# A change to a kernel

A Trainium2 kernel in raw Bass. Each change is traced through the code before it is run; then its result is given, and at the end why.

## The inputs

From the reference program:

~~~python
D_MODEL = 1024
BATCH = 1
SEQ = 512
DEPTH = 1
D_RNN = 1280
N_RNN_BLOCKS = 10
RNN_BLOCK = D_RNN // N_RNN_BLOCKS
RNN_CONV_WIDTH = 4
LRU_C = 8.0
N_HEADS = 8
HEAD_DIM = 128
D_ATTN = N_HEADS * HEAD_DIM
Q_BLOCK = 128
D_FF = 3 * D_MODEL
FFN_CONV_WIDTH = 3
RMS_EPS = 1e-6
SPLIT_SIZES = (D_RNN, D_RNN, D_ATTN, D_ATTN, D_ATTN, N_HEADS, 2 * D_MODEL)
D_IN = sum(SPLIT_SIZES)
N_MOD = 6
kernel_name = "hybrid_rglru_fox_convffn_adaln"
_drawn_inputs = setup_inputs
def setup_inputs(seed: int = 0) -> dict:
    key = jax.random.key(seed)
    ks = iter(jax.random.split(key, 40))
    nrm = lambda shape, s: jax.random.normal(next(ks), shape, jnp.float32) * s
    L = DEPTH
    a0 = jax.random.uniform(next(ks), (L, D_RNN), jnp.float32, 0.9, 0.999)
    return {
        "x": nrm((BATCH, SEQ, D_MODEL), 1.0),
        "c": nrm((BATCH, D_MODEL), 1.0),
        "w_ada": nrm((L, D_MODEL, N_MOD * D_MODEL), D_MODEL ** -0.5),
        "b_ada": nrm((L, N_MOD * D_MODEL), 0.01),
        "g_norm1": 1.0 + nrm((L, D_MODEL), 0.02),
        "w_in": nrm((L, D_MODEL, D_IN), D_MODEL ** -0.5),
        "w_rnn_conv": nrm((L, RNN_CONV_WIDTH, D_RNN), RNN_CONV_WIDTH ** -0.5),
        "b_rnn_conv": nrm((L, D_RNN), 0.01),
        "w_lru_a": nrm((L, N_RNN_BLOCKS, RNN_BLOCK, RNN_BLOCK), RNN_BLOCK ** -0.5),
        "b_lru_a": nrm((L, D_RNN), 0.01),
        "w_lru_i": nrm((L, N_RNN_BLOCKS, RNN_BLOCK, RNN_BLOCK), RNN_BLOCK ** -0.5),
        "b_lru_i": nrm((L, D_RNN), 0.01),
        "lru_lambda": jnp.log(a0) - jnp.log1p(-a0),
        "b_fgate": 3.0 + nrm((L, N_HEADS), 0.1),
        "w_proj_rnn": nrm((L, D_RNN, D_MODEL), D_RNN ** -0.5),
        "w_proj_attn": nrm((L, D_ATTN, D_MODEL), D_ATTN ** -0.5),
        "w_out": nrm((L, D_MODEL, D_MODEL), D_MODEL ** -0.5),
        "g_norm2": 1.0 + nrm((L, D_MODEL), 0.02),
        "w_ffn_up": nrm((L, D_MODEL, 2 * D_FF), D_MODEL ** -0.5),
        "w_ffn_conv": nrm((L, FFN_CONV_WIDTH, D_FF), FFN_CONV_WIDTH ** -0.5),
        "b_ffn_conv": nrm((L, D_FF), 0.01),
        "w_ffn_down": nrm((L, D_FF, D_MODEL), D_FF ** -0.5),
        "w_ada_final": nrm((D_MODEL, 2 * D_MODEL), D_MODEL ** -0.5),
        "b_ada_final": nrm((2 * D_MODEL,), 0.01),
        "g_final": 1.0 + nrm((D_MODEL,), 0.02),
    }
def setup_inputs(seed=0):
    import zlib
    import numpy as np
    out = dict(_drawn_inputs(seed))
    spreads = {}
    factors = {'b_ada': 3.691,
     'g_norm1': 5.088,
     'b_rnn_conv': 8.0,
     'b_lru_a': 35.389,
     'b_lru_i': 31.582,
     'b_fgate': 64.0,
     'g_norm2': 4.952,
     'b_ffn_conv': 37.322,
     'b_ada_final': 5.46,
     'g_final': 9.714}
    for name, (base, spread) in spreads.items():
        noise = np.random.default_rng([zlib.crc32(name.encode()), seed]).standard_normal(out[name].shape)
        drawn = base * np.exp(spread * noise) if base else spread * noise
        out[name] = __import__('jax').numpy.asarray(drawn.astype(out[name].dtype))
    for name, factor in factors.items():
        out[name] = (out[name] * factor).astype(out[name].dtype)
    return out
~~~

## The kernel

This version passes the check below. Parts that the changes do not touch are left out, as marked.

~~~python
import concourse.bass as bass
from concourse import mybir
from contextlib import ExitStack
FP32 = mybir.dt.float32
F32R = mybir.dt.float32r
BF16 = mybir.dt.bfloat16
ACT = mybir.ActivationFunctionType
ALU = mybir.AluOpType
AX_X = mybir.AxisListType.X
ds = bass.ds
P = 128
T = 512
NB = T // P
D = 1024
KD = D // P
DR = 1280
NR = DR // P
H = 8
DFF = 3 * D
NF = DFF // P
EPS = 1e-6
LRU_C = 8.0
MASKED = -1e30
RING = 2
ARENA_KB = 206
COL_XR, COL_GR = 0, DR
COL_Q = 2 * DR
COL_K, COL_V = COL_Q + D, COL_Q + 2 * D
COL_FL = COL_Q + 3 * D
COL_MR = COL_FL + H
COL_MA = COL_MR + D
C_RNN = 0
C_MIX = C_RNN + NR
C_ATT = C_MIX + 2 * KD
C_PRA = C_ATT + 4 * H // 2
C_OUT = C_PRA + KD // 2
C_UP = C_OUT + KD // 2
C_DOWN = C_UP + NF
C_END = C_DOWN + NF // 2
V_BADA = 0
V_G1 = V_BADA + 5 * KD
V_CW = V_G1 + KD
V_ROWS_A = V_CW + 4 * NR
V_CB = V_ROWS_A
V_BA, V_BI, V_LAM = V_CB + NR, V_CB + 2 * NR, V_CB + 3 * NR
V_G2 = V_LAM + NR
V_ROWS_B = V_G2 + KD
V_FW = V_ROWS_B
V_FB = V_FW + 3 * NF
V_END = V_FB + NF
M_SH1, M_SC1, M_GT1, M_SH2, M_SC2 = (KD * v for v in range(5))
N_COLS, N_START = 10, 4
def hybrid_block(nc, x, c, w_ada, b_ada, g_norm1, w_in, w_rnn_conv, b_rnn_conv, w_lru_a, b_lru_a,
# ... lines 54 to 57 left out
    with ctx:
        def sem(name):
            return ctx.enter_context(nc.semaphore(name))
        KB = 1024
        base = -(-nc.sbuf_base // 32) * 32
        ctx.enter_context(nc.sbuf_tensor("arena", [P, ARENA_KB * KB // 4], FP32))
        def at(name, kb, shape, dtype=FP32):
            return nc.alloc_sbuf_tensor_at(name, shape, dtype, offset=base + int(kb * KB))
        HI, LO = 0, 1
        h = at("h", 0, [P, 2, KD, T], F32R)
        wsplit = at("wsplit", 32, [P, RING, 2, 2048], F32R)
        wraw = at("wraw", 64, [P, RING, 2048])
# ... lines 70 to 130 left out
        def cols(a, n):
            return small[:, a:a + n]
# ... lines 133 to 138 left out
        lam_a, lam_e, lam_t, lam_u, lam_p = (cols(56 + NR * j, NR) for j in range(5))
        sp_m8, sp_m16, sp_p8 = (cols(106 + NR * j, NR) for j in range(3))
# ... lines 141 to 144 left out
        ps = ctx.enter_context(nc.psum_tensor("ps", [P, 8, T], FP32))
        xT_dram = nc.dram_tensor("xT_dram", [P, KD, T], FP32).ap()
        nF_dram = nc.dram_tensor("nF_dram", [H, T], FP32).ap()
        w_in_v = w_in[0].rearrange("(k p) n -> p k n", p=P)
# ... lines 149 to 173 left out
        w_hi = sem("w_hi")
        w_lo = sem("w_lo")
# ... lines 176 to 183 left out
        lam_step = sem("lam_step")
        lam_exp = sem("lam_exp")
# ... lines 186 to 192 left out
        xT_copied = sem("xT_copied")
# ... lines 194 to 197 left out
        ada_part = sem("ada_part")
# ... lines 199 to 210 left out
        exp_done = sem("exp_done")
# ... lines 212 to 276 left out
        def landed(c0, i=0, stride=2):
            return 16 * (c0 // 2 + 1) + 8 * stride * i
        def whole(c0, i=0, stride=2):
            return c0 + RING + 1 + stride * i
        def first(c0, i=0, stride=2):
            return c0 + 1 - (2 * KD if c0 >= C_ATT - 4 else 0) + stride * i
        def wait_from(eng, s, value):
            if not isinstance(value, int) or value > 0:
                eng.wait_ge(s, value)
        S_AT = [(2, 0), (4, 0), (2, P), (3, 0)]
        S_ORDER = (0, 2, 3, 1)
        S_READY = (2, 2, 3, 4)
        P_AT = [0, P, 3 * P, 6 * P]
        PT_EVAC = [(5, 0, 4 * P, 0), (6, 0, 4 * P, 4 * P), (4, 2 * P, 2 * P, 8 * P)]
        PT_AT = {0: (5, 0, 0), 1: (6, 0, 4 * P), 3: (6, 3 * P, 7 * P), 2: (4, 2 * P, 8 * P)}
        SCALE = float(P) ** -0.5
        block = ctx.enter_context(nc.Block())
        @block.sync
        def _(sp):
            def load(c0, i, src, k, n, stride=2):
                s = c0 % 2
                sp.wait_ge(w_lo, c0 + 1 + stride * i)
                sp.dma_start(wraw[:, s, 0:k * n].rearrange("p (k n) -> p k n", k=k), src)\
                  .then_inc(w_loaded[s], 16)
            def load_ada(idx, src):
                for s in range(2):
                    sp.wait_ge(ada_part, 8 * idx + 4 * s - 20)
                    sp.dma_start(ada_raw[:, s], src[:, 4 * s:4 * s + 4, :]).then_inc(ada_loaded[s], 16)
            def cols_of(v, col, n):
                return v[:, :, ds(col, n)]
            def load_first(n):
                if n >= 6:
                    sp.wait_ge(ada_mm, 1)
                sp.dma_start(ada_first[:, n % 6],
                             cols_of(w_ada_v, T * (n // 2), T)[:, 4 * (n % 2):4 * (n % 2) + 4, :])\
                  .then_inc(ada_first_loaded[n], 16)
            sp.dma_start(ccol, c[0].rearrange("(k p) -> p k", p=P), allow_slow_non_contiguous=True)\
              .then_inc(c_loaded, 16)
            load_first(0)
            load_first(1)
            for b in range(NB):
                sp.dma_start(x_nat[:, b], x_v[:, b]).then_inc(x_loaded[b], 16)
            for n in range(2, 6):
                load_first(n)
            load(C_RNN, 0, cols_of(w_in_v, COL_XR, 256), KD, 256)
            load_first(6)
            load_first(7)
            load(C_RNN + 1, 0, cols_of(w_in_v, COL_GR, 256), KD, 256)
            def load_lru(blocks):
                sp.dma_start(lru_raw[:, 0], w_la_v[:, blocks, :]).then_inc(lru_loaded, 16)
                sp.dma_start(lru_raw[:, 1], w_li_v[:, blocks, :]).then_inc(lru_loaded, 16)
            sp.wait_ge(ada_mm, 2)
            load_lru(ds(0, 2))
            with sp.Fori(1, NR // 2) as i:
                load(C_RNN, i, cols_of(w_in_v, COL_XR + 256 * i, 256), KD, 256)
                load(C_RNN + 1, i, cols_of(w_in_v, COL_GR + 256 * i, 256), KD, 256)
                sp.wait_ge(lru_lo, 1 + i)
# ... lines 334 to 342 left out
            def load_nF(i4):
                row = nF_dram.rearrange("(a h) t -> a (h t)", a=1)[:, ds(i4 * (T // 2), 2 * T)]
                sp.dma_start(nFb[:, :, :].rearrange("p h t -> p (h t)"), row.broadcast_to([P, 2 * T]))\
                  .then_inc(nF_loaded, 16)
# ... lines 347 to 369 left out
            def load_up(i):
                load(C_UP, i, cols_of(w_up_v, 256 * i, 256), KD, 256)
                load(C_UP + 1, i, cols_of(w_up_v, DFF + 256 * i, 256), KD, 256)
# ... lines 373 to 395 left out
        def _(pool):
            pool.memset(ident[:, :], 0.0).then_inc(consts, 1)
            pool.memset(maskb[:, :], 0.0).then_inc(consts, 1)
            pool.wait_ge(consts, 2)
            pool.affine_select(out=ident[:, :], in_=ident[:, :], compare_op=ALU.not_equal, fill=1.0,
                               base=0, pattern=[[-1, P]], channel_multiplier=1).then_inc(consts, 1)
            pool.affine_select(out=maskb[:, :], in_=maskb[:, :], compare_op=ALU.is_ge, fill=MASKED,
                               base=0, pattern=[[-1, P]], channel_multiplier=1).then_inc(consts, 1)
            pool.wait_ge(consts, 4)
            pool.tensor_copy(identb[:, :], ident[:, :]).then_inc(consts, 1)
            pool.memset(ones[:, :], 1.0).then_inc(consts, 1)
            pool.memset(onesrow[:, :], 1.0).then_inc(consts, 1)
            with pool.Fori(0, NR // 2) as i:
                for t in range(2):
                    pool.wait_ge(sig_done, 4 * i + t + 1)
                    pool.wait_ge(conv_tap, 6 * i + 3 * t + 3)
                    pool.tensor_tensor(ig[:, t], ig[:, t], xc[:, t], ALU.mult).then_inc(ix_done, 1)
                for t in range(2):
                    pool.wait_ge(gelu_done, 2 * i + t + 1)
                    pool.wait_ge(scan_done, 2 * i + t + 1)
                    pool.tensor_tensor(gl[:, t], gl[:, t], th[:, t], ALU.mult).then_inc(y_done, 1)
            for n in range(2 * NB - 1):
                b, cs = n // 2, slice(T * (n % 2), T * (n % 2) + T)
                pool.wait_ge(o_mul, n + 1)
                pool.tensor_tensor(o_nat[:, b, cs], o_nat[:, b, cs], bc[:, 1, cs], ALU.add).then_inc(o_add, 1)
        @block.scalar
        def _(ae):
            def hi(c0, i=0, n=2048, stride=2):
                s = c0 % 2
                ae.wait_ge(w_loaded[s], landed(c0, i, stride))
                ae.wait_ge(w_used, c0 + 1 + stride * i)
                ae.activation(wsplit[:, s, HI, 0:n], wraw[:, s, 0:n], ACT.Copy).then_inc(w_hi, 1)
            def rows(a, r0, src, n):
                ae.dma_start(vrows[r0:r0 + n, a], src).then_inc(vec_loaded, 16)
            def as_rows(v):
                return v.rearrange("(r p) -> r p", p=P)
# ... lines 432 to 442 left out
            rows(2, V_FB - V_ROWS_B, as_rows(b_ffn_conv[0]), NF)
            ae.dma_start(fw[:, :, :], w_in_v[:, :, COL_FL:COL_FL + H]).then_inc(small_loaded, 16)
            ae.dma_start(bfg[:, :], b_fgate[0].rearrange("(h a) -> h a", a=1)).then_inc(small_loaded, 16)
            for b in range(NB):
# ... lines 447 to 449 left out
            for k in range(KD):
                ae.wait_ge(xT_mm, k + 1)
                ae.activation(xT_out[:, k], ps[:, 2 + k % 4, :], ACT.Copy).then_inc(xT_copied, 1)
            ae.wait_ge(xT_copied, KD)
            ae.dma_start(xT_dram, xT_out[:, :, :]).then_inc(xT_stored, 16)
            ae.wait_ge(ms1_mean, 1)
            ae.activation(rs1, ss1, ACT.Sqrt).then_inc(ms1_sqrt, 1)
            ae.wait_ge(lam_step, 1)
            ae.activation(lam_e, lam_a, ACT.Exp).then_inc(lam_exp, 1)
            ae.wait_ge(small_loaded, 32)
            ae.activation(fws[:, HI].rearrange("p k h -> p (k h)"),
# ... lines 461 to 467 left out
            def conv_first(i, t):
                wait_from(ae, xr_part, 4 * i + 2 * t - 2)
                wait_from(ae, ix_done, 2 * i + t - 1)
                if t == 0:
                    ae.wait_ge(tile0, first(C_RNN, i))
                else:
                    ae.wait_ge(w_used, whole(C_RNN, i))
                ae.activation(xc[:, t], ps[:, t, :], ACT.Identity,
                              scale=vec[:, ds(V_CW + 3 * NR + t + 2 * i, 1)],
                              bias=vec[:, ds(V_CB + t + 2 * i, 1)]).then_inc(conv0, 1)
            def lru_high(i):
                ae.wait_ge(lru_loaded, 32 + 32 * i)
                wait_from(ae, gate_mm, 4 * i)
                ae.activation(lru_w[:, HI].rearrange("p a n d -> p (a n d)"),
                              lru_raw[:, :].rearrange("p a n d -> p (a n d)"), ACT.Copy)\
                  .then_inc(lru_hi, 1)
            def gates_first(i):
                wait_from(ae, y_part, 4 * i)
                for t in range(2):
                    if t == 0:
                        ae.wait_ge(tile0, first(C_RNN + 1, i))
                    else:
                        ae.wait_ge(w_used, whole(C_RNN + 1, i))
                    ae.activation(gl[:, t], ps[:, 2 + t, :], ACT.Gelu_apprx_tanh).then_inc(gelu_done, 1)
                ae.wait_ge(gate_mm, 4 * i + 4)
# ... lines 493 to 498 left out
            def gates_exp(i, pair=(0, 1)):
                for t in pair:
                    ae.wait_ge(sig_done, 4 * i + 3 + t)
                    for dst, col, fn in ((av, sp_m8, ACT.Exp), (ev, sp_m16, ACT.Exp), (th, sp_p8, ACT.Tanh)):
                        ae.activation(dst[:, t], rg[:, t], fn, scale=col[:, ds(2 * i + t, 1)])\
                          .then_inc(exp_done, 1)
            def gates_sqrt(i):
                for t in range(2):
                    ae.wait_ge(q_done, 2 * i + t + 1)
                    ae.activation(ev[:, t], ev[:, t], ACT.Sqrt).then_inc(sqrt_done, 1)
            def rnn_step(i, inner=True):
                if inner:
                    hi(C_RNN + 1, i)
                    gates_first(i - 1)
                conv_first(i, 0)
                if inner:
                    gates_exp(i - 1)
                conv_first(i, 1)
                hi(C_RNN + 2, i)
                lru_high(i)
                if inner:
                    gates_sqrt(i - 1)
            rnn_step(0, inner=False)
            with ae.Fori(1, NR // 2) as i:
                rnn_step(i)
            def branch_gate(j, c0, i=0):
                ae.wait_ge(w_used, whole(c0, i))
                ae.activation(merged_a[:, j], ps[:, 0 if c0 != C_MIX + 1 else 1, :], ACT.Sigmoid)\
                  .then_inc(sigr_done, 1)
            i = NR // 2 - 1
            hi(C_MIX + 1, 0, KD * P)
            gates_first(i)
            gates_exp(i, (0,))
# ... lines 532 to 547 left out
            def qk_hi(i, t, which):
                c0 = C_ATT + which
                if t == 0:
                    ae.wait_ge(tile0, first(c0, i, 4))
                else:
                    ae.wait_ge(w_used, whole(c0, i, 4))
                ae.activation(qk[:, t, which, HI], ps[:, t, :], ACT.Copy,
                              scale=SCALE if which == 0 else 1.0).then_inc(att_hi, 1)
            def v_hi(i, half):
                if half == 0:
                    ae.wait_ge(tile0, first(C_ATT + 2, i, 4))
                else:
                    ae.wait_ge(w_used, whole(C_ATT + 2, i, 4))
                ae.activation(vh[:, HI, 2 * half:2 * half + 2].rearrange("p b d -> p (b d)"),
                              ps[:, half, :], ACT.Copy).then_inc(att_hi, 1)
            def gate_a(i, t):
                if t == 0:
                    ae.wait_ge(tile0, first(C_ATT - 1, i, 4))
                else:
                    ae.wait_ge(w_used, whole(C_ATT - 1, i, 4))
                ae.activation(sig_a[:, 2 * (i - 1) + t], ps[:, t, :], ACT.Sigmoid).then_inc(siga_done, 1)
            def exps(i, t):
                for turn, qb in enumerate(S_ORDER):
                    pr = prob[:, t, P_AT[qb]:P_AT[qb] + P * (qb + 1)]
                    ae.wait_ge(s_max, 8 * (i - 1) + 4 * t + turn + 1)
                    ae.activation(pr, pr, ACT.Exp, bias=nmx[:, t, qb:qb + 1],
                                  accum_out=psum_row[:, t, qb:qb + 1]).then_inc(p_exp, 1)
            def probs_hi(i, t):
                for g, (bank, a, n, to) in enumerate(PT_EVAC):
                    ae.wait_ge(t_mm, 6 * (i - 1) + 3 * t + g + 1)
                    ae.activation(pt[:, HI, to:to + n], ps[:, bank, a:a + n], ACT.Copy).then_inc(pt_hi, 1)
            def y_hi(i, t):
                ae.wait_ge(pv_mm, 2 * (i - 1) + t + 1)
                ae.activation(yatt[:, HI, 2 * (i - 1) + t], ps[:, 7, :], ACT.Copy).then_inc(ya_hi, 1)
            def att_step(i):
                hi(C_ATT, i, stride=4)
# ... lines 584 to 629 left out
            def x1_rows(half):
                for b in range(NB):
                    ae.wait_ge(x1n_mm, 4 * half + b + 1)
                    ae.activation(x1_nat[:, b, T * half:T * half + T], ps[:, 4 + b, :], ACT.Copy)\
                      .then_inc(x1n_done, 1)
# ... lines 635 to 657 left out
            def down_hi(c0, i=0):
                hi(c0, i)
                for u in range(2):
                    n = 2 * (c0 - C_DOWN) + u
                    ae.wait_ge(act_done, n + 1 + 4 * i)
                    ae.activation(act_s[:, 2 * (c0 % 2) + u, HI], act[:, n + 4 * i], ACT.Copy)\
                      .then_inc(act_hi, 1)
# ... lines 665 to 698 left out
        def _(ve):
            F = FP32
            def lo(c0, i=0, n=2048, stride=2):
                s = c0 % 2
                ve.wait_ge(w_hi, c0 + 1 + stride * i)
                ve.tensor_tensor(wsplit[:, s, LO, 0:n], wraw[:, s, 0:n],
                                 wsplit[:, s, HI, 0:n].bitcast(F), ALU.subtract).then_inc(w_lo, 1)
            def ada(idx):
                first_ones = isinstance(idx, int) and idx < N_START
                if not (first_ones and idx == 2):
                    ve.wait_ge(ada_mm, idx)
                for k in range(KD):
                    if first_ones:
                        if k % 4 == 0:
                            ve.wait_ge(ada_first_loaded[2 * idx + k // 4], 16)
                        w = ada_first[:, (2 * idx + k // 4) % 6, k % 4]
                    else:
                        if k % 4 == 0:
                            ve.wait_ge(ada_loaded[k // 4], 16 * (idx - N_START) + 16)
                        w = ada_raw[:, k // 4, k % 4]
                    if k == 0:
                        ve.tensor_scalar(ada_acc[:, :], w, cact[:, 0:1], None, ALU.mult)\
                          .then_inc(ada_part, 1)
                    else:
                        ve.wait_ge(ada_part, 8 * (idx - 2) + k)
                        ve.scalar_tensor_tensor(ada_acc[:, :], w, cact[:, k:k + 1], ada_acc[:, :],
                                                ALU.mult, ALU.add).then_inc(ada_part, 1)
            def ada_store(idx, bank=6):
                ve.wait_ge(ada_mm, idx + 1)
                ve.tensor_tensor(ada_diag[:, :].rearrange("p (j n) -> p j n", j=4),
                                 ps[:, bank, :].rearrange("p (j n) -> p j n", j=4),
                                 ident[:, :].rearrange("p (a n) -> p a n", a=1).broadcast_to([P, 4, P]),
                                 ALU.mult).then_inc(ada_pick, 1)
                ve.wait_ge(ada_pick, idx + 1)
                m = mod[:, ds(4 * idx, 4)]
                ve.tensor_reduce(m, ada_diag[:, :].rearrange("p (j n) -> p j n", j=4), AX_X, ALU.add)\
                  .then_inc(ada_sum, 1)
                ve.wait_ge(ada_sum, idx + 1)
                ve.tensor_tensor(m, m, vec[:, ds(V_BADA + 4 * idx, 4)], ALU.add).then_inc(ada_out, 1)
            def ada_store_row(idx):
                ve.wait_ge(ada_mm, idx + 1)
                row = bc[:, :, :].rearrange("p v d -> p (v d)")[:, ds(T * idx - T * N_COLS, T)]
                ve.tensor_tensor(row, ps[:, 6, :], row, ALU.add).then_inc(ada_out, 1)
# ... lines 742 to 749 left out
                  .then_inc(cact_row, 1)
            ve.wait_ge(ms1_sum, NB)
            ve.tensor_scalar(ss1, ss1, 1.0 / D, EPS, ALU.mult, ALU.add).then_inc(ms1_mean, 1)
            ve.wait_ge(ms1_sqrt, 1)
            ve.reciprocal(rs1, rs1).then_inc(rs1_done, 1)
            ve.wait_ge(rs1_done, 1)
            for b in range(NB):
                ve.tensor_scalar(diag1[:, P * b:P * b + P], ident[:, :], rs1[:, b:b + 1], None, ALU.mult)\
                  .then_inc(diag1_done, 1)
            ve.wait_ge(vec_mm, 1)
            ve.tensor_copy(vec[:, :], ps[:, 0, 0:V_END]).then_inc(vec_ok, 1)
            ve.wait_ge(vec_ok, 1)
            lam = vec[:, V_LAM:V_LAM + NR]
            ve.scalar_tensor_tensor(lam_a, lam, -1.0, lam, ALU.mult, ALU.min).then_inc(lam_step, 1)
            ada_store(0)
            ada(2)
            n = 1
            def lam_do(ins):
                nonlocal n
                ins.then_inc(lam_step, 1)
                n += 1
                ve.wait_ge(lam_step, n)
            ve.wait_ge(lam_exp, 1)
            lam_do(ve.tensor_scalar(lam_t, lam_e, 2.0, None, ALU.add))
            lam_do(ve.reciprocal(lam_t, lam_t))
            lam_do(ve.tensor_tensor(lam_t, lam_t, lam_e, ALU.mult))
            lam_do(ve.tensor_tensor(lam_u, lam_t, lam_t, ALU.mult))
            lam_do(ve.tensor_scalar(lam_p, lam_u, 2.0 / 17, 2.0 / 15, ALU.mult, ALU.add))
            for d in (13, 11, 9, 7, 5, 3, 1):
                lam_do(ve.tensor_tensor(lam_p, lam_p, lam_u, ALU.mult))
                lam_do(ve.tensor_scalar(lam_p, lam_p, 2.0 / d, None, ALU.add))
            lam_do(ve.tensor_tensor(lam_p, lam_p, lam_t, ALU.mult))
            lam_do(ve.tensor_scalar(lam_u, lam, -1.0, 0.0, ALU.mult, ALU.max))
            lam_do(ve.tensor_tensor(lam_p, lam_p, lam_u, ALU.add))
            lam_do(ve.tensor_scalar(sp_m8, lam_p, -LRU_C, None, ALU.mult))
            lam_do(ve.tensor_scalar(sp_m16, lam_p, -2 * LRU_C, None, ALU.mult))
            lam_do(ve.tensor_scalar(sp_p8, lam_p, LRU_C, None, ALU.mult))
            ada_store(1, 1)
            ada_store(2)
            ve.wait_ge(fw_hi, 1)
            ve.tensor_tensor(fws[:, LO].rearrange("p k h -> p (k h)"), fw[:, :, :].rearrange("p k h -> p (k h)"),
                             fws[:, HI].rearrange("p k h -> p (k h)").bitcast(F), ALU.subtract).then_inc(fw_lo, 1)
            lo(C_RNN)
            ada(3)
            lo(C_RNN + 1)
            ada_store(3, 1)
            ve.wait_ge(ada_out, 4)
            ve.scalar_tensor_tensor(gs1, mod[:, M_SC1:M_SC1 + KD], 1.0, vec[:, V_G1:V_G1 + KD],
                                    ALU.add, ALU.mult).then_inc(gs_done, 1)
            ve.wait_ge(gs_done, 1)
            ve.wait_ge(rs1_mm, 1)
            ve.wait_ge(xT_copied, KD)
            def h_low(k):
                ve.wait_ge(h_hi, k + 1)
                ve.scalar_tensor_tensor(h[:, LO, k], htmp[:, k % 2], mod[:, M_SH1 + k:M_SH1 + k + 1],
                                        h[:, HI, k].bitcast(F), ALU.add, ALU.subtract).then_inc(h_lo, 1)
            for k in range(KD):
                wait_from(ve, h_lo, k - 1)
# ... lines 808 to 812 left out
            def conv(i, t):
                ve.wait_ge(conv0, 2 * i + t + 1)
                for d in range(1, 4):
                    if d > 1:
                        ve.wait_ge(conv_tap, 6 * i + 3 * t + d - 1)
                    ve.scalar_tensor_tensor(xc[:, t, d:T], ps[:, t, 0:T - d],
                                            vec[:, ds(V_CW + (3 - d) * NR + t + 2 * i, 1)], xc[:, t, d:T],
                                            ALU.mult, ALU.add).then_inc(conv_tap, 1)
            def xr_split(i, t):
                wait_from(ve, gate_mm, 4 * i)
                ve.wait_ge(conv_tap, 6 * i + 3 * t + 3)
                ve.tensor_copy(xrs[:, t, HI], xc[:, t]).then_inc(xr_part, 1)
                ve.wait_ge(xr_part, 4 * i + 2 * t + 1)
                ve.tensor_tensor(xrs[:, t, LO], xc[:, t], xrs[:, t, HI].bitcast(F), ALU.subtract)\
                  .then_inc(xr_part, 1)
            def lru_low(i):
                ve.wait_ge(lru_hi, 1 + i)
                ve.tensor_tensor(lru_w[:, LO].rearrange("p a n d -> p (a n d)"),
                                 lru_raw[:, :].rearrange("p a n d -> p (a n d)"),
                                 lru_w[:, HI].rearrange("p a n d -> p (a n d)").bitcast(F), ALU.subtract)\
                  .then_inc(lru_lo, 1)
            def decay(i, t):
                ve.wait_ge(exp_done, 6 * i + 3 * t + 3)
                ve.scalar_tensor_tensor(ev[:, t], ev[:, t], 1.0, th[:, t], ALU.add, ALU.mult)\
                  .then_inc(q_done, 1)
            def recur(i, t):
                ve.wait_ge(sqrt_done, 2 * i + t + 1)
                ve.wait_ge(ix_done, 2 * i + t + 1)
                ve.tensor_tensor(ig[:, t], ev[:, t], ig[:, t], ALU.mult).then_inc(u_done, 1)
                ve.wait_ge(u_done, 2 * i + t + 1)
                ve.tensor_tensor_scan(th[:, t], av[:, t], ig[:, t], 0.0, ALU.mult, ALU.add)\
                  .then_inc(scan_done, 1)
            def y_split(i, t):
                ve.wait_ge(y_done, 2 * i + t + 1)
                ve.tensor_copy(yrnn[:, HI, 2 * i + t], gl[:, t]).then_inc(y_part, 1)
                ve.wait_ge(y_part, 4 * i + 2 * t + 1)
                ve.tensor_tensor(yrnn[:, LO, 2 * i + t], gl[:, t], yrnn[:, HI, 2 * i + t].bitcast(F),
                                 ALU.subtract).then_inc(y_part, 1)
            def rnn_step(i, inner=True):
                if inner:
                    lo(C_RNN + 1, i)
                conv(i, 0)
                xr_split(i, 0)
                if inner:
                    decay(i - 1, 0)
                    decay(i - 1, 1)
                conv(i, 1)
                xr_split(i, 1)
                lo(C_RNN + 2, i)
                lru_low(i)
                if inner:
                    recur(i - 1, 0)
                    recur(i - 1, 1)
                    y_split(i - 1, 0)
                    y_split(i - 1, 1)
            rnn_step(0, inner=False)
            ve.wait_ge(xT_stored, 16)
            ve.wait_ge(h_tmp, KD)
            with ve.Fori(1, NR // 2) as i:
                rnn_step(i)
            def gate_product(j, c0, i=0):
                ve.wait_ge(sigr_done, j + 1)
                ve.wait_ge(w_used, whole(c0, i))
                ve.tensor_tensor(merged_a[:, j], ps[:, 2 if c0 != C_MIX + 15 else 3, :], merged_a[:, j], ALU.mult)\
                  .then_inc(mixa_done, 1)
            i = NR // 2 - 1
# ... lines 879 to 888 left out
            ve.wait_ge(consts, 7)
            ve.tensor_scalar(fl1[:, :], ps[0:H, 3, :], bfg[:, 0:1], None, ALU.add).then_inc(fl_step, 1)
            ve.wait_ge(fl_step, 1)
            ve.scalar_tensor_tensor(fl2[:, :], fl1[:, :], -1.0, fl1[:, :], ALU.mult, ALU.min).then_inc(fl_step, 1)
            ve.wait_ge(fl_act, 1)
            ve.tensor_scalar(fl2[:, :], fl2[:, :], 1.0, None, ALU.add).then_inc(fl_step, 1)
            ve.tensor_scalar(fl1[:, :], fl1[:, :], 0.0, None, ALU.min).then_inc(fl_step, 1)
            ve.wait_ge(fl_act, 2)
            ve.wait_ge(fl_step, 4)
            ve.tensor_tensor(fl1[:, :], fl2[:, :], fl1[:, :], ALU.subtract).then_inc(fl_step, 1)
            ve.wait_ge(fl_step, 5)
            ve.tensor_tensor_scan(nF[:, :], onesrow[:, :], fl1[:, :], 0.0, ALU.mult, ALU.add)\
# ... lines 901 to 914 left out
            def qk_lo(i, t, which):
                n0 = 1 + 2 * which + t
                ve.wait_ge(att_hi, n0 + 6 * i)
                ve.scalar_tensor_tensor(qk[:, t, which, LO], ps[:, t, :], SCALE if which == 0 else 1.0,
                                        qk[:, t, which, HI].bitcast(F), ALU.mult, ALU.subtract)\
                  .then_inc(att_lo, 1)
            def v_lo(i, half):
                ve.wait_ge(att_hi, 5 + half + 6 * i)
                sl = slice(2 * half, 2 * half + 2)
                ve.tensor_tensor(vh[:, LO, sl].rearrange("p b d -> p (b d)"), ps[:, half, :],
                                 vh[:, HI, sl].rearrange("p b d -> p (b d)").bitcast(F), ALU.subtract)\
                  .then_inc(att_lo, 1)
            def scores_add(i, t):
                if t == 0:
                    ve.wait_ge(nF_loaded, 16 * i)
                for turn, qb in enumerate(S_ORDER):
                    n = P * (qb + 1)
                    bank, a = S_AT[qb]
                    pr = prob[:, t, P_AT[qb]:P_AT[qb] + n]
                    ve.wait_ge(s_mm, 8 * (i - 1) + 4 * t + S_READY[turn])
                    ve.scalar_tensor_tensor(pr, ps[:, bank, a:a + n], nFq[:, qb, ds(2 * (i - 1) + t, 1)],
                                            nFb[:, t, 0:n], ALU.subtract, ALU.add).then_inc(s_add, 1)
                    ve.wait_ge(s_add, 8 * (i - 1) + 4 * t + turn + 1)
                    ve.tensor_reduce(nmx[:, t, qb:qb + 1], pr, AX_X, ALU.max, negate=True).then_inc(s_max, 1)
            def probs_norm(i, t):
                ve.wait_ge(p_exp, 8 * (i - 1) + 4 * t + 4)
                ve.reciprocal(rsum[:, t], psum_row[:, t]).then_inc(p_rec, 1)
                ve.wait_ge(p_rec, 2 * (i - 1) + t + 1)
                for qb in range(NB):
                    pr = prob[:, t, P_AT[qb]:P_AT[qb] + P * (qb + 1)]
                    ve.tensor_scalar(pr, pr, rsum[:, t, qb:qb + 1], None, ALU.mult).then_inc(p_norm, 1)
            def probs_lo(i, t):
                for g, (bank, a, n, to) in enumerate(PT_EVAC):
                    ve.wait_ge(pt_hi, 6 * (i - 1) + 3 * t + g + 1)
                    ve.tensor_tensor(pt[:, LO, to:to + n], ps[:, bank, a:a + n],
                                     pt[:, HI, to:to + n].bitcast(F), ALU.subtract).then_inc(pt_lo, 1)
            def y_lo(i, t):
                ve.wait_ge(ya_hi, 2 * (i - 1) + t + 1)
                ve.tensor_tensor(yatt[:, LO, 2 * (i - 1) + t], ps[:, 7, :],
                                 yatt[:, HI, 2 * (i - 1) + t].bitcast(F), ALU.subtract).then_inc(ya_lo, 1)
# ... lines 955 to 1049 left out
            def h2_low(k):
                ve.wait_ge(h2_hi, k + 1)
                ve.scalar_tensor_tensor(h[:, LO, k], htmp2[:, k % 2], mod[:, M_SH2 + k:M_SH2 + k + 1],
                                        h[:, HI, k].bitcast(F), ALU.add, ALU.subtract).then_inc(h2_lo, 1)
# ... lines 1054 to 1060 left out
            def down_lo(c0, i=0):
                lo(c0, i)
                for u in range(2):
                    n = 2 * (c0 - C_DOWN) + u
                    sl = 2 * (c0 % 2) + u
                    ve.wait_ge(act_hi, n + 1 + 4 * i)
                    ve.tensor_tensor(act_s[:, sl, LO], act[:, n + 4 * i], act_s[:, sl, HI].bitcast(F),
                                     ALU.subtract).then_inc(act_lo, 1)
# ... lines 1069 to 1105 left out
            def gate_y(b):
                for half in range(2):
                    n, cs = 2 * b + half, slice(T * half, T * half + T)
                    ve.wait_ge(down_mm, n + 1)
                    ve.tensor_tensor(x2[:, b, cs], ps[:, n, :], bc[:, 0, cs], ALU.mult).then_inc(x2_mul, 1)
                for half in range(2):
                    n, cs = 2 * b + half, slice(T * half, T * half + T)
                    ve.wait_ge(x2_mul, n + 1)
                    ve.tensor_tensor(x2[:, b, cs], x2[:, b, cs], x1_nat[:, b, cs], ALU.add).then_inc(x2_add, 1)
            ve.wait_ge(bc_done, 1)
            gate_y(0)
            for b in range(NB):
# ... lines 1118 to 1125 left out
                ve.wait_ge(ms3_sqrt, b + 1)
                ve.reciprocal(rs3[:, b:b + 1], rs3[:, b:b + 1]).then_inc(rs3_done, 1)
                ve.wait_ge(rs3_done, b + 1)
                for half in range(2):
# ... lines 1130 to 1136 left out
        def _(te):
            def mm3(dst, lhs, rhs, start, stop):
                te.matmul(dst, lhs(LO), rhs(HI), start=start, stop=False)
                te.matmul(dst, lhs(HI), rhs(LO), start=False, stop=False)
                return te.matmul(dst, lhs(HI), rhs(HI), start=False, stop=stop)
            def w_tile(s, k, t, n):
                return lambda part: wsplit[:, s, part, k * n + P * t:k * n + P * t + P]
            def features(x_, k):
                return lambda part: x_[:, part, k]
            def project(c0, x_, bank, t, n=256, kk=KD, ready=None):
                for k in range(kk):
                    if ready:
                        ready(k)
                    ins = mm3(ps[:, bank, :], w_tile(c0 % 2, k, t, n), features(x_, k), k == 0, k == kk - 1)
                return ins
            def project2(c0, x_, bank, ready):
                for k in range(KD):
                    ready(k)
                    for t in range(2):
                        ins = mm3(ps[:, bank + t, :], w_tile(c0 % 2, k, t, 256), features(x_, k),
                                  k == 0, k == KD - 1)
                        if k == KD - 1:
                            ins.then_inc(tile0 if t == 0 else w_used, 1)
            def ada_total(idx, bank=6, free=0):
                te.wait_ge(ada_part, 8 * (idx - 2) + 8)
                te.wait_ge(ada_out, idx - free)
                te.matmul(ps[:, bank, :], ones[:, :], ada_acc[:, :], start=True, stop=True).then_inc(ada_mm, 1)
            def ada_whole(idx, bank):
                for k in range(KD):
                    if k % 4 == 0:
                        te.wait_ge(ada_first_loaded[2 * idx + k // 4], 16)
                    ins = te.matmul(ps[:, bank, :], cact_rows[:, k], ada_first[:, 2 * idx + k // 4, k % 4],
                                    start=k == 0, stop=k == KD - 1)
                ins.then_inc(ada_mm, 1)
            te.sem_inc(w_used, RING)
            te.wait_ge(cact_row, KD)
# ... lines 1173 to 1175 left out
            for k in range(KD):
                if k >= 4:
                    te.wait_ge(xT_copied, k - 3)
                for b in range(NB):
                    ins = te.transpose(ps[:, 2 + k % 4, P * b:P * b + P], x_nat[:, b, P * k:P * k + P],
                                       ident[:, :])
                ins.then_inc(xT_mm, 1)
            te.wait_ge(diag1_done, NB)
            te.matmul(ps[:, 7, :], ones[:, :], diag1[:, :], start=True, stop=True).then_inc(rs1_mm, 1)
            te.wait_ge(vec_loaded, 16 * 10)
            te.transpose(ps[:, 0, 0:V_ROWS_A], vrows[0:V_ROWS_A, 0], ident[0:V_ROWS_A, 0:V_ROWS_A])
            nb_, nc_ = V_ROWS_B - V_ROWS_A, V_END - V_ROWS_B
            te.transpose(ps[:, 0, V_ROWS_A:V_ROWS_B], vrows[0:nb_, 1], ident[0:nb_, 0:nb_])
            te.transpose(ps[:, 0, V_ROWS_B:V_END], vrows[0:nc_, 2], ident[0:nc_, 0:nc_]).then_inc(vec_mm, 1)
            ada_whole(1, 1)
            ada_total(2, 6, 1)
            ada_total(3, 1, 1)
            def rnn_gates(i):
                te.wait_ge(lru_lo, 2 + i)
                wait_from(te, sig_done, 4 * i)
                for t in range(2):
                    te.wait_ge(xr_part, 4 * i + 2 * t + 2)
                    for g in range(2):
                        mm3(ps[:, 4 + 2 * g + t, :], lambda part: lru_w[:, part, g, t],
                            lambda part: xrs[:, t, part], True, True).then_inc(gate_mm, 1)
            def rnn_step(i, peeled=False):
                te.wait_ge(w_lo, whole(C_RNN, i))
                if peeled:
                    project2(C_RNN, h, 0, lambda k: te.wait_ge(h_lo, k + 1))
                else:
                    te.wait_ge(conv_tap, 6 * i)
                    project(C_RNN, h, 0, 0).then_inc(tile0, 1)
                    project(C_RNN, h, 1, 1).then_inc(w_used, 1)
                te.wait_ge(w_lo, whole(C_RNN + 1, i))
                wait_from(te, gelu_done, 2 * i)
                project(C_RNN + 1, h, 2, 0).then_inc(tile0, 1)
                project(C_RNN + 1, h, 3, 1).then_inc(w_used, 1)
                rnn_gates(i)
            rnn_step(0, peeled=True)
            with te.Fori(1, NR // 2) as i:
                rnn_step(i)
            def gate_mr(c0, bank, i=0):
                te.wait_ge(w_lo, whole(c0, i))
                project(c0, h, bank, 0, P).then_inc(w_used, 1)
            def proj_rnn(c0, bank, i=0, y_ready=None):
                te.wait_ge(w_lo, whole(c0, i))
                project(c0, yrnn, bank, 0, P, NR, y_ready).then_inc(w_used, 1)
            te.wait_ge(conv_tap, 3 * NR)
# ... lines 1224 to 1227 left out
            for k in range(KD):
                ins = mm3(ps[0:H, 3, :], lambda part: fws[:, part, k], features(h, k), k == 0, k == KD - 1)
            ins.then_inc(fl_mm, 1)
            proj_rnn(C_MIX + 2, 2, 0, lambda k: te.wait_ge(y_part, 2 * k + 2))
            te.wait_ge(sigr_done, 2)
# ... lines 1233 to 1244 left out
            for b in range(NB):
                ins = te.transpose(ps[:, 1, H * b:H * b + H], nF[:, P * b:P * b + P], ident[0:H, 0:H])
            ins.then_inc(nFq_mm, 1)
            def qk_proj(i, which, t):
                c0 = C_ATT + which
                if t == 0:
                    te.wait_ge(w_lo, whole(c0, i, 4))
                project(c0, h, t, t).then_inc(tile0 if t == 0 else w_used, 1)
            def v_proj(i):
                te.wait_ge(w_lo, whole(C_ATT + 2, i, 4))
                s = C_ATT % 2
                for b in range(NB):
# ... lines 1257 to 1265 left out
            def gate_proj(i, t):
                if t == 0:
                    te.wait_ge(w_lo, whole(C_ATT - 1, i, 4))
                te.wait_ge(att_lo, 6 * (i - 1) + 5 + t)
                project(C_ATT - 1, h, t, t).then_inc(tile0 if t == 0 else w_used, 1)
            def scores(i, t):
                te.wait_ge(att_lo, 6 * (i - 1) + 4)
                if t == 1:
                    te.wait_ge(s_add, 8 * (i - 1) + 4)
                for qb in S_ORDER:
                    n = P * (qb + 1)
                    bank, a = S_AT[qb]
                    mm3(ps[:, bank, a:a + n], lambda part: qk[:, t, 0, part, P * qb:P * qb + P],
                        lambda part: qk[:, t, 1, part, 0:n], True, False)
                    te.matmul(ps[:, bank, a + n - P:a + n], identb[:, :], maskb[:, :], start=False, stop=True)\
                      .then_inc(s_mm, 1)
            def prob_transposes(i, t):
                te.wait_ge(p_norm, 8 * (i - 1) + 4 * t + 4)
                for kbs in ((0,), (1, 3), (2,)):
                    if kbs == (2,) and t == 0:
                        te.wait_ge(s_add, 8 * (i - 1) + 8)
                    for kb in kbs:
                        bank, a, _ = PT_AT[kb]
                        for qb in range(kb, NB):
                            at_ = a + P * (qb - kb)
                            pcol = P_AT[qb] + P * kb
                            ins = te.transpose(ps[:, bank, at_:at_ + P], prob[:, t, pcol:pcol + P], ident[:, :])
                    ins.then_inc(t_mm, 1)
            def weighted(i, t):
                te.wait_ge(pt_lo, 6 * (i - 1) + 3 * t + 3)
                if t == 1:
                    te.wait_ge(ya_lo, 2 * (i - 1) + 1)
                for kb in range(NB):
                    n = T - P * kb
                    a = PT_AT[kb][2]
                    ins = mm3(ps[:, 7, P * kb:T], lambda part: vh[:, part, kb, P * t:P * t + P],
                              lambda part: pt[:, part, a:a + n], kb == 0, kb == NB - 1)
                ins.then_inc(pv_mm, 1)
# ... lines 1304 to 1337 left out
            def pra_first(k0, k1, t):
                for k in range(k0, k1):
                    te.wait_ge(ya_lo, k + 1)
                    ins = mm3(ps[:, t, :], w_tile(C_PRA % 2, k, t, 256), features(yatt, k), k == 0, k == KD - 1)
                return ins
# ... lines 1343 to 1364 left out
            def x1_transposes(half, blocks=range(NB)):
                for b in blocks:
                    for j in range(4):
                        ins = te.transpose(ps[:, 4 + b, P * j:P * j + P], x1T[:, 4 * half + j, P * b:P * b + P],
                                           ident[:, :])
                    ins.then_inc(x1n_mm, 1)
# ... lines 1371 to 1395 left out
            def up_step(i, peeled=False):
                te.wait_ge(w_lo, whole(C_UP, i))
                if peeled:
                    project2(C_UP, h, 0, lambda k: te.wait_ge(h2_lo, k + 1))
                else:
                    te.wait_ge(fconv_tap, 4 * i)
                    project(C_UP, h, 0, 0).then_inc(tile0, 1)
                    project(C_UP, h, 1, 1).then_inc(w_used, 1)
                te.wait_ge(w_lo, whole(C_UP + 1, i))
                wait_from(te, act_done, 2 * i)
                project(C_UP + 1, h, 2, 0).then_inc(tile0, 1)
                project(C_UP + 1, h, 3, 1).then_inc(w_used, 1)
# ... lines 1408 to 1414 left out
            def down_half(s, u, b, half, start, stop):
                return mm3(ps[:, 2 * b + half, :], lambda part: act_s[:, 2 * s + u, part, P * b:P * b + P],
                           lambda part: wsplit[:, s, part, D * u + T * half:D * u + T * half + T], start, stop)
            def down_chunk(c0, i=0, start=False):
                te.wait_ge(w_lo, whole(c0, i))
                te.wait_ge(act_lo, 2 * (c0 - C_DOWN) + 2 + 4 * i)
                for u in range(2):
                    for b in (2, 3, 0, 1):
                        if start and u == 0 and b == 2:
                            te.wait_ge(ada_out, 16)
                        if start and u == 0 and b == 0:
                            te.wait_ge(act_done, NF)
                        for half in range(2):
                            ins = down_half(c0 % 2, u, b, half, start and u == 0, False)
                ins.then_inc(w_used, 1)
# ... lines 1430 to 1446 left out
INPUTS = ["x", "c", "w_ada", "b_ada", "g_norm1", "w_in", "w_rnn_conv", "b_rnn_conv", "w_lru_a", "b_lru_a",
          "w_lru_i", "b_lru_i", "lru_lambda", "b_fgate", "w_proj_rnn", "w_proj_attn", "w_out", "g_norm2",
          "w_ffn_up", "w_ffn_conv", "b_ffn_conv", "w_ffn_down", "w_ada_final", "b_ada_final", "g_final"]
def kernel(**inputs):
# ... lines 1451 to 1455 left out
    for name in INPUTS:
        a = np.ascontiguousarray(inputs[name])
        arrays[f"in_{name}"] = a
        args.append(nc.dram_tensor(f"in_{name}", a.shape, mybir.dt.from_np(a.dtype), kind="ExternalInput").ap())
    args.append(nc.dram_tensor("out_x", (1, T, D), FP32, kind="ExternalOutput").ap())
# ... lines 1461 to 1464 left out
~~~

## The check

Each version is built for the chip and then run in the instruction-level simulator with its race detector on. The run must end, and the outputs must be finite and agree with the reference within bounds. A version can fail by a data race, a semaphore race, a deadlock, NaN or inf, wrong values, a read of memory that it has not written, or a refusal by the build. The simulator fills memory that was never written with NaN and refuses most reads of bytes that still belong to an earlier tile.

## Change 1, to the kernel above

~~~diff
--- before.py
+++ after.py
@@ -290,6 +290,7 @@
         PT_EVAC = [(5, 0, 4 * P, 0), (6, 0, 4 * P, 4 * P), (4, 2 * P, 2 * P, 8 * P)]
         PT_AT = {0: (5, 0, 0), 1: (6, 0, 4 * P), 3: (6, 3 * P, 7 * P), 2: (4, 2 * P, 8 * P)}
         SCALE = float(P) ** -0.5
+        LAM_STEPS = 26
         block = ctx.enter_context(nc.Block())
         @block.sync
         def _(sp):
@@ -300,7 +301,7 @@
                   .then_inc(w_loaded[s], 16)
             def load_ada(idx, src):
                 for s in range(2):
-                    sp.wait_ge(ada_part, 8 * idx + 4 * s - 20)
+                    sp.wait_ge(ada_part, 8 * (idx - 4) + 4 * s + 4)
                     sp.dma_start(ada_raw[:, s], src[:, 4 * s:4 * s + 4, :]).then_inc(ada_loaded[s], 16)
             def cols_of(v, col, n):
                 return v[:, :, ds(col, n)]
@@ -318,9 +319,9 @@
                 sp.dma_start(x_nat[:, b], x_v[:, b]).then_inc(x_loaded[b], 16)
             for n in range(2, 6):
                 load_first(n)
-            load(C_RNN, 0, cols_of(w_in_v, COL_XR, 256), KD, 256)
             load_first(6)
             load_first(7)
+            load(C_RNN, 0, cols_of(w_in_v, COL_XR, 256), KD, 256)
             load(C_RNN + 1, 0, cols_of(w_in_v, COL_GR, 256), KD, 256)
             def load_lru(blocks):
                 sp.dma_start(lru_raw[:, 0], w_la_v[:, blocks, :]).then_inc(lru_loaded, 16)
@@ -405,6 +406,10 @@
             pool.tensor_copy(identb[:, :], ident[:, :]).then_inc(consts, 1)
             pool.memset(ones[:, :], 1.0).then_inc(consts, 1)
             pool.memset(onesrow[:, :], 1.0).then_inc(consts, 1)
+            pool.wait_ge(w_hi, C_RNN + 2)
+            pool.wait_ge(w_lo, C_RNN + RING + 1)
+            pool.tensor_tensor(wsplit[:, 1, LO], wraw[:, 1], wsplit[:, 1, HI].bitcast(FP32), ALU.subtract)\
+                .then_inc(w_lo, 1)
             with pool.Fori(0, NR // 2) as i:
                 for t in range(2):
                     pool.wait_ge(sig_done, 4 * i + t + 1)
@@ -519,6 +524,7 @@
                 if inner:
                     gates_sqrt(i - 1)
             rnn_step(0, inner=False)
+            ae.wait_ge(lam_step, LAM_STEPS)
             with ae.Fori(1, NR // 2) as i:
                 rnn_step(i)
             def branch_gate(j, c0, i=0):
@@ -705,7 +711,7 @@
                                  wsplit[:, s, HI, 0:n].bitcast(F), ALU.subtract).then_inc(w_lo, 1)
             def ada(idx):
                 first_ones = isinstance(idx, int) and idx < N_START
-                if not (first_ones and idx == 2):
+                if not first_ones:
                     ve.wait_ge(ada_mm, idx)
                 for k in range(KD):
                     if first_ones:
@@ -720,7 +726,7 @@
                         ve.tensor_scalar(ada_acc[:, :], w, cact[:, 0:1], None, ALU.mult)\
                           .then_inc(ada_part, 1)
                     else:
-                        ve.wait_ge(ada_part, 8 * (idx - 2) + k)
+                        ve.wait_ge(ada_part, 8 * (idx - 3) + k)
                         ve.scalar_tensor_tensor(ada_acc[:, :], w, cact[:, k:k + 1], ada_acc[:, :],
                                                 ALU.mult, ALU.add).then_inc(ada_part, 1)
             def ada_store(idx, bank=6):
@@ -756,43 +762,20 @@
             for b in range(NB):
                 ve.tensor_scalar(diag1[:, P * b:P * b + P], ident[:, :], rs1[:, b:b + 1], None, ALU.mult)\
                   .then_inc(diag1_done, 1)
+            ada(3)
             ve.wait_ge(vec_mm, 1)
             ve.tensor_copy(vec[:, :], ps[:, 0, 0:V_END]).then_inc(vec_ok, 1)
             ve.wait_ge(vec_ok, 1)
             lam = vec[:, V_LAM:V_LAM + NR]
             ve.scalar_tensor_tensor(lam_a, lam, -1.0, lam, ALU.mult, ALU.min).then_inc(lam_step, 1)
             ada_store(0)
-            ada(2)
-            n = 1
-            def lam_do(ins):
-                nonlocal n
-                ins.then_inc(lam_step, 1)
-                n += 1
-                ve.wait_ge(lam_step, n)
-            ve.wait_ge(lam_exp, 1)
-            lam_do(ve.tensor_scalar(lam_t, lam_e, 2.0, None, ALU.add))
-            lam_do(ve.reciprocal(lam_t, lam_t))
-            lam_do(ve.tensor_tensor(lam_t, lam_t, lam_e, ALU.mult))
-            lam_do(ve.tensor_tensor(lam_u, lam_t, lam_t, ALU.mult))
-            lam_do(ve.tensor_scalar(lam_p, lam_u, 2.0 / 17, 2.0 / 15, ALU.mult, ALU.add))
-            for d in (13, 11, 9, 7, 5, 3, 1):
-                lam_do(ve.tensor_tensor(lam_p, lam_p, lam_u, ALU.mult))
-                lam_do(ve.tensor_scalar(lam_p, lam_p, 2.0 / d, None, ALU.add))
-            lam_do(ve.tensor_tensor(lam_p, lam_p, lam_t, ALU.mult))
-            lam_do(ve.tensor_scalar(lam_u, lam, -1.0, 0.0, ALU.mult, ALU.max))
-            lam_do(ve.tensor_tensor(lam_p, lam_p, lam_u, ALU.add))
-            lam_do(ve.tensor_scalar(sp_m8, lam_p, -LRU_C, None, ALU.mult))
-            lam_do(ve.tensor_scalar(sp_m16, lam_p, -2 * LRU_C, None, ALU.mult))
-            lam_do(ve.tensor_scalar(sp_p8, lam_p, LRU_C, None, ALU.mult))
             ada_store(1, 1)
-            ada_store(2)
+            ada_store(2, 5)
             ve.wait_ge(fw_hi, 1)
             ve.tensor_tensor(fws[:, LO].rearrange("p k h -> p (k h)"), fw[:, :, :].rearrange("p k h -> p (k h)"),
                              fws[:, HI].rearrange("p k h -> p (k h)").bitcast(F), ALU.subtract).then_inc(fw_lo, 1)
             lo(C_RNN)
-            ada(3)
-            lo(C_RNN + 1)
-            ada_store(3, 1)
+            ada_store(3)
             ve.wait_ge(ada_out, 4)
             ve.scalar_tensor_tensor(gs1, mod[:, M_SC1:M_SC1 + KD], 1.0, vec[:, V_G1:V_G1 + KD],
                                     ALU.add, ALU.mult).then_inc(gs_done, 1)
@@ -865,7 +848,30 @@
                     recur(i - 1, 1)
                     y_split(i - 1, 0)
                     y_split(i - 1, 1)
+            ve.wait_ge(w_lo, RING + 2)
             rnn_step(0, inner=False)
+            n = 1
+            def lam_do(ins):
+                nonlocal n
+                ins.then_inc(lam_step, 1)
+                n += 1
+                ve.wait_ge(lam_step, n)
+            ve.wait_ge(lam_exp, 1)
+            lam_do(ve.tensor_scalar(lam_t, lam_e, 2.0, None, ALU.add))
+            lam_do(ve.reciprocal(lam_t, lam_t))
+            lam_do(ve.tensor_tensor(lam_t, lam_t, lam_e, ALU.mult))
+            lam_do(ve.tensor_tensor(lam_u, lam_t, lam_t, ALU.mult))
+            lam_do(ve.tensor_scalar(lam_p, lam_u, 2.0 / 17, 2.0 / 15, ALU.mult, ALU.add))
+            for d in (13, 11, 9, 7, 5, 3, 1):
+                lam_do(ve.tensor_tensor(lam_p, lam_p, lam_u, ALU.mult))
+                lam_do(ve.tensor_scalar(lam_p, lam_p, 2.0 / d, None, ALU.add))
+            lam_do(ve.tensor_tensor(lam_p, lam_p, lam_t, ALU.mult))
+            lam_do(ve.tensor_scalar(lam_u, lam, -1.0, 0.0, ALU.mult, ALU.max))
+            lam_do(ve.tensor_tensor(lam_p, lam_p, lam_u, ALU.add))
+            lam_do(ve.tensor_scalar(sp_m8, lam_p, -LRU_C, None, ALU.mult))
+            lam_do(ve.tensor_scalar(sp_m16, lam_p, -2 * LRU_C, None, ALU.mult))
+            lam_do(ve.tensor_scalar(sp_p8, lam_p, LRU_C, None, ALU.mult))
+            assert n == LAM_STEPS
             ve.wait_ge(xT_stored, 16)
             ve.wait_ge(h_tmp, KD)
             with ve.Fori(1, NR // 2) as i:
@@ -1158,7 +1164,7 @@
                         if k == KD - 1:
                             ins.then_inc(tile0 if t == 0 else w_used, 1)
             def ada_total(idx, bank=6, free=0):
-                te.wait_ge(ada_part, 8 * (idx - 2) + 8)
+                te.wait_ge(ada_part, 8 * (idx - 3) + 8)
                 te.wait_ge(ada_out, idx - free)
                 te.matmul(ps[:, bank, :], ones[:, :], ada_acc[:, :], start=True, stop=True).then_inc(ada_mm, 1)
             def ada_whole(idx, bank):
@@ -1182,14 +1188,15 @@
                 ins.then_inc(xT_mm, 1)
             te.wait_ge(diag1_done, NB)
             te.matmul(ps[:, 7, :], ones[:, :], diag1[:, :], start=True, stop=True).then_inc(rs1_mm, 1)
+            ada_whole(1, 1)
             te.wait_ge(vec_loaded, 16 * 10)
             te.transpose(ps[:, 0, 0:V_ROWS_A], vrows[0:V_ROWS_A, 0], ident[0:V_ROWS_A, 0:V_ROWS_A])
             nb_, nc_ = V_ROWS_B - V_ROWS_A, V_END - V_ROWS_B
             te.transpose(ps[:, 0, V_ROWS_A:V_ROWS_B], vrows[0:nb_, 1], ident[0:nb_, 0:nb_])
             te.transpose(ps[:, 0, V_ROWS_B:V_END], vrows[0:nc_, 2], ident[0:nc_, 0:nc_]).then_inc(vec_mm, 1)
-            ada_whole(1, 1)
-            ada_total(2, 6, 1)
-            ada_total(3, 1, 1)
+            te.wait_ge(xT_copied, KD)
+            ada_whole(2, 5)
+            ada_total(3, 6, 2)
             def rnn_gates(i):
                 te.wait_ge(lru_lo, 2 + i)
                 wait_from(te, sig_done, 4 * i)
~~~

### Trace

1. The diff, hunk by hunk.
- Adds `LAM_STEPS = 26`.
- `load_ada` waits `8 * (idx - 4) + 4 * s + 4` on `ada_part` instead of `8 * idx + 4 * s - 20`.
- The first `load(C_RNN, ...)` moves behind `load_first(6)` and `load_first(7)`.
- Pool gains the low split of `wsplit[:, 1, LO]`, with waits on `w_hi` and `w_lo` and an increment of `w_lo`.
- The scalar engine waits for `lam_step` 26 before its loop.
- `ada` skips its `ada_mm` wait for every first index; its `ada_part` base becomes `idx - 3`.
- On the vector engine, `ada(3)` moves ahead of the `vec_mm` wait, `ada(2)` and `lo(C_RNN + 1)` go, `ada_store(2)` uses bank 5, `ada_store(3)` bank 6, and the lambda chain moves behind `rnn_step(0)`, which now follows a wait for `w_lo`.
- `ada_total` rebases on `idx - 3`.
- On the tensor engine `ada_whole(1, 1)` moves before the vector transposes, `ada_whole(2, 5)` replaces `ada_total(2, 6, 1)`, and `ada_total(3, 6, 2)` takes bank 6.

2. Counts of `ada_part`. Only `ada(3)` and later indices increment it. `ada(3)` gives 1 to 8; its step k waits `8 * 0 + k`, so k = 1 waits 1 and k = 7 waits 7. `ada(4)` waits 8 + k, and its k = 0 has no accumulator read. `ada_total(3)` waits 8, `ada_total(4)` waits 16. `load_ada(4)` waits 4 and 8, `load_ada(5)` waits 12 and 16: each half is reloaded after four products of the previous index. All printed users agree. Any further use in unprinted lines cannot be checked.

3. Is `ada_acc` overwritten too early? `ada(3)` is its first writer, so the dropped `ada_mm` wait protected nothing by that name. `ada(4)` still waits `ada_mm` 4, reached by `ada_total(3)`. An overlap of `ada_acc` with `diag1`, which the tensor engine may still be reading, depends on the omitted allocation lines and is not guessed.

4. The slots of `ada_first`. `ada_whole(2)` reads `2 * idx + k // 4`, slots 4 and 5, after `ada_first_loaded[4]` and `[5]`. `ada(3)` reads 6 % 6 and 7 % 6, slots 0 and 1, after `[6]` and `[7]`. Those loads wait `ada_mm` 1; the only place `ada_mm` can first rise is index 0, whose call is in omitted lines, and `ada_store(0)` depends on that same first increment. Slots 0 and 1 are then free.

5. The counts of `ada_mm`: index 0 gives 1, `ada_whole(1)` 2, `ada_whole(2)` 3, `ada_total(3)` 4. `ada_store(idx)` waits idx + 1, so 1, 2, 3, 4 in that order.

6. PSUM banks.
- Bank 1: `ada_whole(1, 1)` writes, `ada_store(1, 1)` reads. The next writer, `project2` into banks 0 and 1, waits `h_lo`, which the vector engine increments after all four stores.
- Bank 5: the x transposes use `2 + k % 4`, so bank 5 last holds k = 7. `te.wait_ge(xT_copied, KD)` closes that read before `ada_whole(2, 5)`. The next printed writer is `rnn_gates`, bank 4 + 0 + 1, behind `lru_lo` 2; the vector engine raises that after `ada_store(2, 5)`, which itself waits for `ada_pick`.
- Bank 6: `ada_total(3, 6, 2)` waits `ada_out` 1, so `ada_store(0)` has read. `ada_store(3)` reads bank 6 before `rnn_gates` overwrites it, by the same `lru_lo`.
- Bank 0: the vector transposes go there while `ada_store` touches others. One group per bank at a time, so the zero region in the Trainium skill's PSUM page does no harm.

7. The Pool split. `load` waits `w_lo` 1 and 2 for chunks 0 and 1, and `whole(0)` is 3, so the ring starts at 2 (the initial increment is not printed). `lo(C_RNN)` makes 3; Pool waits `w_hi` 2 and `w_lo` 3, then makes 4. `wraw[:, 1]` and both split halves are [128, 2048]; `w_hi` 2 means chunk 1 landed and its high half is complete. All operands are in SBUF, which Pool can read and write; PSUM is not touched. The Trainium skill's GPSIMD page gives no bar to such a subtract.

8. Can two increments of `w_lo` meet one wait? The third comes only from the vector engine; the fourth is behind Pool's wait for 3; the fifth, `lo(C_RNN + 2)`, is behind `ve.wait_ge(w_lo, RING + 2)`. The sequence is fully ordered. The tensor engine waits 4 for chunk 1, and `load(C_RNN + 1, 1)` waits 4 before refilling `wraw[:, 1]`. `hi(C_RNN + 1, 1)` waits `w_used` 4, after the matmuls that waited `w_lo` 4. Nothing overwrites Pool's operands early.

9. A cycle? Pool needs `hi` of chunks 0 and 1 on the scalar engine (omitted lines), loads that wait only on `ada_mm` 1, and `lo(C_RNN)`. Pool's seven constant instructions are issued before it. The vector engine reaches `ada(3)` after `diag1`, and needs only loads 6 and 7. The tensor engine needs `diag1_done`, loads, and `xT_copied`, which the scalar engine supplies before it waits `ms1_mean`. No printed cycle.

10. The lambda chain. n starts at 1; five steps give 6, seven pairs give 20, three more 23, three scales 26. The assert holds. The readers of `sp_m8`, `sp_m16` and `sp_p8` are `gates_exp`, first called for index 0 inside the loop, behind `ae.wait_ge(lam_step, LAM_STEPS)`. The vector engine's `rnn_step(0)` needs only `conv_first`, `hi(C_RNN + 2)` and `lru_high(0)`, all issued before that wait. Each step waits on its predecessor, so the same-engine stale read the Trainium skill's Vector page describes is closed. `vec` is complete by `vec_ok`.

11. `load_lru` still waits `ada_mm` 2. Formerly that also followed the last printed read of `cact_rows` and the vector transposes; now `ada_whole(2)` reads `cact_rows` afterwards and the transposes come afterwards. If `lru_raw` shares bytes with `cact_rows` or `vrows`, this is a race; if it shares only slots 2 and 3, or none, it is sound. The addresses are omitted, so this stays open.

12. Values: `ada_whole(2)` sums k through PSUM with `cact_rows`, as indices 0 and 1 do; the store picks the diagonal. The result matches the removed product and total up to rounding.

13. Weighing. Every printed count, bank and ordering closes. The riskiest new access is Pool's write of `wsplit[:, 1, LO]`, closed by `pool.wait_ge(w_hi, C_RNN + 2)` and the waits for `w_lo` 4. The remaining doubt is a shared address in omitted allocations, which would show as a data race. The forecast is a pass.

Verdict before the run: it passes the check (chance of passing: 69 in 100).

### Result

The version passed the check.

## Why change 1 passed

A near version failed with a data race:

~~~text
RaceCondition: Single-core race (core 0)
READ(small_112) without proper synchronization with prior op WRITE(small_112) which is DVE instruction #91, but this READ is only synchronized with DVE instructions through #68.
Prior Instruction I-1537 : DVE TensorScalarPtr wait:S[lam_step]>=23 out=[dt.float32@small_112_set+106:[[160, 128], [1, 10]]] in=[dt.float32@small_112_set+96:[[160, 128], [1, 10]], -8] op0=AluOpType.mult reverse0=False op1=AluOpType.bypass reverse1=False apply_transpose=False is_tensor_scalar_addr=False is_scalar_tensor_tensor=False is_tensor_tensor_scan=False negate_second_output=False  update:S[lam_step]++1
[cut]
~~~

From that version to this one:

~~~diff
--- before.py
+++ after.py
@@ -291,4 +291,5 @@
         PT_AT = {0: (5, 0, 0), 1: (6, 0, 4 * P), 3: (6, 3 * P, 7 * P), 2: (4, 2 * P, 8 * P)}
         SCALE = float(P) ** -0.5
+        LAM_STEPS = 26
         block = ctx.enter_context(nc.Block())
         @block.sync
@@ -524,4 +525,5 @@
                     gates_sqrt(i - 1)
             rnn_step(0, inner=False)
+            ae.wait_ge(lam_step, LAM_STEPS)
             with ae.Fori(1, NR // 2) as i:
                 rnn_step(i)
@@ -761,4 +763,5 @@
                 ve.tensor_scalar(diag1[:, P * b:P * b + P], ident[:, :], rs1[:, b:b + 1], None, ALU.mult)\
                   .then_inc(diag1_done, 1)
+            ada(3)
             ve.wait_ge(vec_mm, 1)
             ve.tensor_copy(vec[:, :], ps[:, 0, 0:V_END]).then_inc(vec_ok, 1)
@@ -768,5 +771,4 @@
             ada_store(0)
             ada_store(1, 1)
-            ada(3)
             ada_store(2, 5)
             ve.wait_ge(fw_hi, 1)
@@ -870,4 +872,5 @@
             lam_do(ve.tensor_scalar(sp_m16, lam_p, -2 * LRU_C, None, ALU.mult))
             lam_do(ve.tensor_scalar(sp_p8, lam_p, LRU_C, None, ALU.mult))
+            assert n == LAM_STEPS
             ve.wait_ge(xT_stored, 16)
             ve.wait_ge(h_tmp, KD)
~~~

The version holds because `ae.wait_ge(lam_step, LAM_STEPS)` stands before the scalar engine's loop. Its first trip calls `gates_exp(0)`, which reads `sp_m8`, `sp_m16` and `sp_p8` as scales. The change put their producers, the `lam_do` chain, behind `rnn_step(0, inner=False)`.

The near version had the moved chain without that wait. Its message names the write: columns 106 on, ten wide, multiplied by -8, after `lam_step` 23, which is `sp_m8`. The cut message does not print the reader; it is likely the first scaled `Exp` of `gates_exp(0)`.

The scalar's other waits (among them `sig_done`, `gate_mm`, `xr_part`, `w_used`) lead back only to the vector engine's `rnn_step(0)`, ending with `lru_low(0)`. The `sp_m8` write is the 23rd `lam_do`; 91 - 23 = 68, the last instruction the message calls synchronized, which fits `lru_low(0)`.

In the earlier passing kernel the chain stood before `lo(C_RNN)` and `rnn_step(0)`, so the same waits covered it. The deciding rule comes from the message: a read must be synchronized with the prior write. `n` runs 1, 6, 20, 23, 26, and `assert n == LAM_STEPS` ties the constant to the count. The other difference, the earlier `ada(3)`, does not touch these columns by name.

On a chip. No chip run of this version is shown, and a pass in the simulator leaves that open.

The trace in hindsight. The forecast was right. Step 10 decided it: it counted the chain to 26 and named the scalar wait ahead of `gates_exp`. The near run confirms that wait is needed, although step 13 ranked Pool's write as riskiest.

Step 9 is false in the "only" of "loads that wait only on `ada_mm` 1": `load_first(6)` and `load_first(7)` wait for that, and the weight loads, issued behind them, wait for `w_lo` 1 and 2 as well. Its conclusion stands, since step 7 places those counts at the ring's start.

Steps 3 and 11 left the shared addresses open because the allocations are omitted; the pass shows no race there in the simulator. Steps 7 and 9 rested partly on the unprinted initial `w_lo` increment and early `hi` calls.

To carry over. When a computation moves later on its engine, check whether every reader on another engine was ordered only by later work on that engine, and give the first reader a wait for the final count of the moved chain.
